# A change to a kernel

A Trainium2 kernel in raw Bass. Each change is traced through the code before it is run; then its result is given, and at the end why.

## The inputs

From the reference program:

~~~python
D_MODEL = 1024
BATCH = 1
SEQ = 256
DEPTH = 2
DEC_BATCH = 8
DEC_SEQ = 8
PAST_LEN = 1024
PAGE_SIZE = 128
N_A = DEPTH // 2
N_B = DEPTH - N_A
HEAD_DIM = 64
H_A = D_MODEL // HEAD_DIM
H_B = D_MODEL // HEAD_DIM
D_FF = ((8 * D_MODEL // 3 + 255) // 256) * 256
LORA_W = 64
LORA_A = 64
LORA_V = 32
LORA_G = 128
ATTN_BLOCK = 128
RMS_EPS = 1e-6
LNX_EPS = 64e-5
kernel_name = 'rwkv7_fox_yoco_macaron_step'
~~~

The reference program's inputs, by name, type and shape:

~~~text
x_prompt: float32 [1, 256, 1024]
x_sample: float32 [8, 8, 1024]
cache_k: float32 [80, 128, 16, 64]
cache_v: float32 [80, 128, 16, 64]
cache_logf: float32 [80, 128, 16]
state_wkv: float32 [1, 8, 16, 64, 64]
state_shift: float32 [1, 8, 1024]
page_table: int32 [8, 8]
ffn_norm: float32 [2, 2, 1024]
ffn_w_in: float32 [2, 2, 1024, 5632]
ffn_w_out: float32 [2, 2, 2816, 1024]
mix_norm: float32 [2, 1024]
rw_mu: float32 [1, 6, 1024]
rw_w_rkv: float32 [1, 3, 1024, 1024]
rw_w0: float32 [1, 1024]
rw_w1: float32 [1, 1024, 64]
rw_w2: float32 [1, 64, 1024]
rw_a0: float32 [1, 1024]
rw_a1: float32 [1, 1024, 64]
rw_a2: float32 [1, 64, 1024]
rw_v0: float32 [0, 1024]
rw_v1: float32 [0, 1024, 32]
rw_v2: float32 [0, 32, 1024]
rw_g1: float32 [1, 1024, 128]
rw_g2: float32 [1, 128, 1024]
rw_k_k: float32 [1, 1024]
rw_k_a: float32 [1, 1024]
rw_r_k: float32 [1, 16, 64]
rw_lnx_w: float32 [1, 1024]
rw_lnx_b: float32 [1, 1024]
rw_w_o: float32 [1, 1024, 1024]
kv_norm: float32 [1024]
w_kv: float32 [1024, 2048]
k_norm: float32 [64]
w_f: float32 [1024, 16]
b_f: float32 [16]
fox_w_q: float32 [1, 1024, 1024]
fox_q_norm: float32 [1, 64]
fox_w_o: float32 [1, 1024, 1024]
~~~

## The kernel

This version passes the check below. Parts that the changes do not touch are left out, as marked.

~~~python
from contextlib import ExitStack
import numpy as np
import concourse.bass as bass
from concourse import mybir
P = 128
D = 1024
DT = D // P
TP, BS, TS = 256, 8, 64
T = TP + TS
QS = TS // BS
H, HD = 16, 64
HP = H // 2
# ... lines 13 to 15 left out
PAGES = PAST // PAGE
C = 64
CHUNKS = T // C
# ... lines 19 to 25 left out
I32 = mybir.dt.int32
# ... lines 27 to 32 left out
def plan_tiles():
    first, owner = {}, []
    def add(name, n, who="d"):
        first[name] = len(owner)
        owner.extend(who * n if len(who) == 1 else who)
# ... lines 38 to 63 left out
    def inverse(n):
        for lv in levels(n):
            add(f"Z{n}_{lv}", 2, "a")
            if n and lv == 1:
                add(f"yc{n - 1}", 1, "a")
# ... lines 69 to 74 stand in the diff
            if n and lv == 2:
                add(f"rep{n - 1}", 4)
    add("Ga0", 2)
# ... lines 78 to 82 left out
    for c in range(CHUNKS):
# ... lines 84 to 88 left out
        if n < CHUNKS:
            add(f"Gb{n}", 2)
            add(f"tokV{n}", 1, "a")
# ... lines 92 to 104 stand in the diff
        add(f"SS{p}", 2, "a")
        if p == 0:
# ... lines 107 to 169 left out
def levels(c):
    return [1, 2, 3, 4, 5] if c < CHUNKS - 1 else [1, 2]
def const_arrays():
    i = np.arange(P)
    head, tok = i // C, i % C
# ... lines 175 to 180 left out
    m["center"] = np.eye(P) - same / HD
    m["eye2"] = tok[:, None] == np.arange(C)[None, :]
# ... lines 183 to 192 stand in the diff
    chunk_mask[:, TP::QS] = 0
    m["chunk"] = chunk_mask
    seq_mask = np.ones((P, T))
# ... lines 196 to 221 left out
def build(nc, A, O):
    first, owner = plan_tiles()
# ... lines 224 to 227 left out
    freed = {"d": [0], "a": [0]}
# ... lines 229 to 241 left out
    with ExitStack() as ctx:
        def sb(name, shape, dt=F32):
            return ctx.enter_context(nc.sbuf_tensor(name, shape, dt))
        sems = {}
        def S(name):
            if name not in sems:
                sems[name] = ctx.enter_context(nc.semaphore(name))
            return sems[name]
# ... lines 250 to 252 left out
                nc.sbuf_tensor("arena", [P, 11 * TW], F32) as arena, nc.sbuf_tensor("extra", [P, 2048], F32) as extra:
# ... lines 254 to 264 left out
        ps = ctx.enter_context(nc.psum_tensor("ps", [P, 8, 512], F32))
# ... lines 266 to 274 left out
        def K(name):
            return const[:, at[name][0]:at[name][1]]
# ... lines 277 to 279 left out
        ident, ones, pair = K("ident"), K("ones"), K("pair")
# ... lines 281 to 313 left out
        tile_done = S("tile_done")
        dve_freed = S("dve_freed_bank")
        act_freed = S("act_freed_bank")
        def bank(t, n=512, rows_=P):
            return ps[0:rows_, t % 8, 0:n]
# ... lines 319 to 328 left out
        def part(s, hi):
            slot, k, _ = slabs[s]
# ... lines 331 to 344 left out
        def buf(j, n=1):
            if j < 5:
                x = xn_f[:, j * 512:(j + n) * 512]
            elif j < 21:
                x = ring[:, (j - 5) // 8, (j - 5) % 8 * 512:((j - 5) % 8 + n) * 512]
            else:
                x = extra[:, (j - 21) * 512:(j - 21 + n) * 512]
            return x.rearrange("p (m c) -> p m c", m=HP)
        X_, D_, W_ = (buf(j) for j in (0, 3, 4))
        Z_ = sb("Z", [P, 512])[:, :].rearrange("p (m c) -> p m c", m=HP)
        center_r = sb("center_r", [P, P], F32R)[:, :]
        def by_head(j, n):
            x = buf(j, n)
            return x.rearrange("p m c -> p (m c)").rearrange("p (h c) -> p h c", h=H)
# ... lines 359 to 372 stand in the diff
        halves_of = [slice(0, HD), slice(HD, P)]
        def S0_(b):
            return A_(6 + b % 2)[:, :, b // 2 * C:(b // 2 + 1) * C]
# ... lines 376 to 383 left out
        Bc, Kc, Vc = ([x[:, c] for c in range(CHUNKS)] for x in by_chunk)
# ... lines 385 to 398 left out
        V_BUFFERS = 11
# ... lines 400 to 409 left out
        def k_page_in(b, j):
            G = b * PAGES + j
            return S(f"k_page{G % K_BUFFERS}"), 16 * (G // K_BUFFERS + 1)
        def v_page_in(b, j):
            if b < BS - 1:
                G = b * PAGES + j
# ... lines 416 to 431 left out
        upto = Z_.rearrange("p m c -> p (m c)")[:, 0:P]
        FT_, LF = extra[0:H, 0:T], extra[0:H, T:2 * T]
        lw = [extra[0:H, (2 + j) * T:(3 + j) * T] for j in range(4)]
# ... lines 435 to 446 stand in the diff
        P_TURNED = [(out_bank + n) % 8 for n in (6, 7)]
# ... lines 448 to 453 left out
        def states_stored(eng):
            for j in range(3):
                eng.wait_ge(S(f"state_out{j}"), 16 * len(range(j, HP, 3)))
        block = ctx.enter_context(nc.Block())
        @block.sync
        def _(sp):
            free_at = [None] * SLOTS
            def load(slot, pieces, frees):
                if free_at[slot]:
                    sp.wait_ge(*free_at[slot])
                for dst, src in pieces:
                    sp.dma_start(dst, src).then_inc(S(f"slab{slot}"), 16)
# ... lines 466 to 475 left out
            def load_dense(name, G=None):
                for q in range(4):
                    s = first_slab[name] + q
                    load_slab(s, cols(dense[name], 0, DT, 256 * q, 256))
                    free_after(s, tile_done, tl(name, 2 * q + 1) + 1)
                    if G is not None:
                        group_page(G + q)
            def load_ffn(n, between=None, G=None):
# ... lines 484 to 542 left out
            def store_states(p):
                sp.wait_ge(act_freed, freed["a"][first[f"SS{p}"] + 2])
# ... lines 545 to 561 left out
            free_after(s, tile_done, first["wo"] + DT)
# ... lines 563 to 570 stand in the diff
            def load_k(b, j):
                G = b * PAGES + j
# ... lines 573 to 576 left out
            def load_v(b, j):
                if b == BS - 1:
                    sp.wait_ge(S("page_turned"), b * PAGES + j + 1)
                elif b * PAGES + j >= V_BUFFERS:
# ... lines 581 to 586 stand in the diff
            sp.wait_ge(S("k_grouped"), 16 * BS * PAGES)
            for q in range(2):
# ... lines 589 to 596 stand in the diff
            for j in range(4):
# ... lines 598 to 606 left out
            def keys(G0, G1):
                for G in range(G0, G1):
                    load_k(G // PAGES, G % PAGES)
# ... lines 610 to 626 left out
            for i in range(6):
                t, g, j = first["y"] + i, i % 3, i // 3
                sp.wait_ge(*((act_freed, freed["a"][t + 1]) if i % 2 else (dve_freed, freed["d"][t + 1])))
                dst = O["y_prompt"][0, g * P:(g + 1) * P] if g < 2 else O["y_sample"].rearrange("b t d -> (b t) d")
# ... lines 631 to 634 left out
        def _(pe):
            def begin(t):
                if t >= 8:
                    who = owner[t - 8]
                    pe.wait_ge({"d": dve_freed, "a": act_freed}[who], freed[who][t - 7])
            def end(mm):
                mm.then_inc(tile_done, 1)
# ... lines 642 to 648 left out
            def dve_done(t):
                pe.wait_ge(dve_freed, freed["d"][t + 1])
            def act_done(t):
                pe.wait_ge(act_freed, freed["a"][t + 1])
# ... lines 653 to 885 left out
            for k in range(DT):
                pe.wait_ge(S("gate_mixed"), k + 1)
                mm = pe.matmul(bank(t, T), g1[:, k, :], xn[:, k, :], start=(k == 0), stop=(k == DT - 1))
            end(mm)
            mixed_gemm("v", 2, 3)
            def states_in(c):
                for b in (2 * c, 2 * c + 1):
                    t = first[f"state_in{c}"] + b % 2
                    begin(t)
                    pe.wait_ge(S(f"state_in{b % 2}"), 16 * (b // 2 + 1))
                    for p in range(HP):
                        mm = pe.transpose(ps[:, t % 8, p * HD:(p + 1) * HD],
                                          state_in[b % 2][0:HD, p * P:(p + 1) * P], ident[0:HD, 0:HD])
                    end(mm)
            def halves(name, body, *waits):
                for hf in range(2):
                    t = first[name] + hf
                    begin(t)
                    for w in waits:
                        w(hf)
                    for q in range(4):
                        mm = body(4 * hf + q, t % 8, q)
                    end(mm)
            def mmul(out, lhsT, rhs, start=True, stop=True):
                return pe.matmul(out, lhsT, rhs, start=start, stop=stop)
            def both(out, lhsT, rhs, start=True, stop=True):
                for pr in halves_of:
                    mm = pe.matmul(out(pr), lhsT(pr), rhs(pr), start=start, stop=stop)
                return mm
            def o(b_, q, n=C, off=0):
                return lambda pr: ps[pr, b_, q * n + off:q * n + off + C]
            def o_wide(b_, q):
                return lambda pr: ps[pr, b_, q * P:(q + 1) * P].rearrange("p (s c) -> p s c", s=2)
            def at_(x, p, c0=0):
                return lambda pr: x[pr, p, c0:c0 + C]
            def eye2(pr):
# ... lines 922 to 936 left out
            def tokens(name, src, c):
                t = first[f"tok{name}{c}"]
                begin(t)
                x = src.rearrange("p m c -> p (m c)")
                for j in range(4):
                    mm = pe.transpose(ps[:, t % 8, j * P:(j + 1) * P], x[:, j * P:(j + 1) * P], ident)
                end(mm)
# ... lines 944 to 953 left out
            def bonus_totals(c):
                t = first[f"bo{c}"]
                begin(t)
                pe.wait_ge(S("rk_ready"), c + 1)
                end(mmul(bank(t).rearrange("p (m c) -> p m c", m=HP), pair, chunk(bonus, c)))
# ... lines 959 to 966 left out
            def spread(c):
                pe.wait_ge(S("y_rn"), c + 1)
                for g in range(4):
# ... lines 970 to 972 left out
                    for j in range(2):
                        mm = mmul(ps[:, t % 8, j * C:(j + 1) * C], K(f"rep{j}")[r, :], rn_[r, :])
                    end(mm)
            def own_state(hf):
# ... lines 977 to 983 stand in the diff
                        for j in range(2):
                            cc, to = p * T + TP + (4 * g + j) * QS, q * P + g * C + j * QS
                            for e, pr in enumerate(halves_of):
# ... lines 987 to 991 left out
                                if (q, g, j) == (3, 1, 1):
                                    end(mm)
# ... lines 994 to 1021 stand in the diff
                        spread(c - 1)
            def sample_tokens(p, x, src):
                t = first[f"SS{p}"]
                uv = BK[p % 2][:, 1 - x]
                for g in range(2):
                    for e in range(2):
                        r = slice(64 * e + 32 * g, 64 * e + 32 * g + 32)
# ... lines 1029 to 1061 left out
            for c in range(CHUNKS):
                n, two = c + 1, c % 2
                sample = n == CHUNKS
# ... lines 1065 to 1078 left out
                halves(f"X{c}", solve_rhs,
# ... lines 1080 to 1082 left out
                       dve_done(first[f"S{c - 1}"] + hf if c else first[f"G{'ab'[hf]}{c}"] + 1))
                if not sample:
# ... lines 1085 to 1091 stand in the diff
                        begin(t)
                        for q in range(4):
# ... lines 1094 to 1114 left out
                if not sample:
# ... lines 1116 to 1119 left out
                    halves(f"S{c}", lambda p, b_, q: heads(b_, q, lambda h_: BK_tok[two][:, h_, :],
                                                          lambda h_: UV[two][:, h_, :], p, True),
                           lambda hf: act_done(first[f"tokK{c}"]),
                           lambda hf: act_done(first[f"U{c}"] + hf))
                else:
# ... lines 1125 to 1138 stand in the diff
                    sample_values(p)
                sample_removals(p)
# ... lines 1141 to 1481 left out
        def _(act):
            def filled(t):
                act.wait_ge(tile_done, t + 1)
# ... lines 1485 to 1630 left out
            def copy_halves(name, dst):
                for hf in range(2):
                    filled(first[name] + hf)
                    act.activation(dst[:, 4 * hf:4 * hf + 4, :],
                                   bank(first[name] + hf, 256).rearrange("p (m c) -> p m c", m=4), ACT.Copy
                                   ).then_inc(act_freed, 1)
            def copy_tokens(name, to):
                t = first[name]
                filled(t)
                for i, rows_ in enumerate(halves_of):
                    x = ps[rows_, t % 8, :].rearrange("p (q e c) -> p q e c", q=4, e=2)
                    for e in range(2):
                        ins = act.activation(to(i, e), x[:, :, e, :], ACT.Copy)
                ins.then_inc(act_freed, 1)
            def own_half(dst):
                return lambda i, e: dst[halves_of[e], 2 * i + e:H:4, :]
            def other_half(dst):
                return lambda i, e: dst[halves_of[1 - e], 2 * i + e:H:4, :]
            def by_pair(dst):
                return lambda i, e: dst[halves_of[e], i:HP:2, :]
            def copy_removals(c):
                def bank_half(hf, e):
                    return ps[halves_of[1 - e], (first[f"U{c}"] + hf) % 8, 0:256].rearrange("p (m c) -> p m c", m=4)
                for hf in range(2):
                    filled(first[f"U{c}"] + hf)
                    for e in range(2):
                        ins = act.activation(UV[c % 2][halves_of[1 - e], 8 * hf + e:8 * hf + 8:2, :], bank_half(hf, e),
                                             ACT.Copy)
                    ins.then_inc(S("removals") if c == CHUNKS - 1 else act_freed, 1)
                if c == CHUNKS - 1:
                    for hf in range(2):
# ... lines 1662 to 1680 stand in the diff
                yc = bank(t).rearrange("p (m c) -> p m c", m=HP)
                act.activation(y_sq[c], yc, ACT.Square).then_inc(S("y_sq"), 1)
                act.activation(chunk(Yf, c), yc, ACT.Copy).then_inc(act_freed, 1)
            def deviation(c):
                filled(first[f"var{c}"])
                act.activation(rn_, bank(first[f"var{c}"], C), ACT.Sqrt, bias=eps_ln, scale=1.0 / HD
                               ).then_inc(act_freed, 1)
# ... lines 1688 to 1692 left out
            def wo_high(c):
                act.wait_ge(S("wo_raw"), c + 1)
                act.activation(chunk(AR_(3), c), chunk(Yf, c), ACT.Copy).then_inc(S("wo_hi"), 1)
            def own_state(hf):
                for e, pr in enumerate(halves_of):
                    t = first[f"own_state{hf}"] + e
                    filled(t)
                    for x, rows_ in enumerate(halves_of):
                        src = ps[rows_, t % 8, :].rearrange("p (y s x c) -> p s y x c", s=2, x=2, c=2 * QS)
                        dst = own_TY[pr, :, 4 * hf:4 * hf + 4, :].rearrange("p s m (g x c) -> p s (m g) x c", g=2, x=2)
                        ins = act.activation(dst[:, :, :, x, :], src[:, :, :, x, :], ACT.Copy)
# ... lines 1704 to 1722 stand in the diff
            for m in range(DT):
                filled(first["g2"] + m)
                act.activation(gf[:, m, :], bank(first["g2"] + m, T), ACT.Copy).then_inc(act_freed, 1)
# ... lines 1726 to 1750 stand in the diff
                    hi(first_slab["wo"])
            act.wait_ge(S("wkv_prompt_out"), 32)
            for p in range(HP):
                if p >= 3:
                    act.wait_ge(S(f"state_out{p % 3}"), 16 * (p // 3))
                for g in range(2):
                    t = first[f"SS{p}"] + g
                    filled(t)
                    act.activation(state_out[p % 3][:, g * 256:(g + 1) * 256], bank(t, 256), ACT.Copy).then_inc(act_freed, 1)
# ... lines 1760 to 1771 left out
            act.wait_ge(dve_freed, freed["d"][first["wo"] + DT])
            act.activation(wf_hi, w_f, ACT.Copy).then_inc(S("wf_hi"), 1)
# ... lines 1774 to 1955 left out
        def _(dve):
            steps = [0]
            def link(ins):
                steps[0] += 1
                ins.then_inc(S("dve_step"), 1)
                dve.wait_ge(S("dve_step"), steps[0])
            def filled(t):
                dve.wait_ge(tile_done, t + 1)
            def free(ins, n=1):
                ins.then_inc(dve_freed, n)
            TT, TS_, STT, CP = dve.tensor_tensor, dve.tensor_scalar, dve.scalar_tensor_tensor, dve.tensor_copy
# ... lines 1967 to 2205 left out
            dve.wait_ge(dve_freed, freed["d"][first["kk_rep"] + DT])
            Ep, Em = A_(6), A_(9)
            r_k = par[:, row_of["rw_r_k"] // P, row_of["rw_r_k"] % P:row_of["rw_r_k"] % P + DT]
            def scan_inputs(cs):
                n = cs.stop - cs.start
# ... lines 2211 to 2267 stand in the diff
                              ).then_inc(S("D_ready"), 1)
            def bonus_out(c):
                t = first[f"bo{c}"]
                filled(t)
                free(TT(chunk(bonus, c), bank(t).rearrange("p (m c) -> p m c", m=HP), Vc[c], ALU.mult))
            def inverse_deviation(c):
                dve.wait_ge(act_freed, freed["a"][first[f"var{c}"] + 1])
                dve.reciprocal(rn_, rn_).then_inc(S("y_rn"), 1)
            def scaled(c):
# ... lines 2277 to 2281 left out
                dve.wait_ge(dve_freed, freed["d"][first[f"rep{c}"] + 4])
                dve.sem_inc(S("y_scaled"), 4)
            def gated(c):
                y = chunk(Yf, c)
                dve.wait_ge(S("y_affine"), DT * c + DT)
                link(TT(y, y, chunk(bonus, c), ALU.add))
                TT(y, y, chunk(gf, c), ALU.mult).then_inc(S("wo_raw"), 1)
            def wo_low(c):
                dve.wait_ge(S("wo_hi"), c + 1)
                low(chunk(AR_(9), c), chunk(Yf, c), chunk(AR_(3), c)).then_inc(S("wo_split"), 1)
            def scale_states(hf):
                filled(first[f"own_state{hf}"] + 1)
                for j in range(2):
                    x = A_(6 + j)[:, 4 * hf:4 * hf + 4, 0:4 * C].rearrange("p m (g c) -> p m g c", c=C)
                    w = Ef[:, 4 * hf:4 * hf + 4, TP + QS * j + QS - 1:T:2 * QS].unsqueeze(3).to_broadcast([P, 4, 4, C])
# ... lines 2297 to 2333 stand in the diff
            inverse(0)
            for c in range(CHUNKS):
                n, two = c + 1, c % 2
                sample = n == CHUNKS
# ... lines 2338 to 2343 stand in the diff
                        hs = slice(4 * hf, 4 * hf + 4)
                        wc = Ef[:, hs, (c + 1) * C - 1:(c + 1) * C].to_broadcast([P, 4, C])
                        if c == 0:
                            free(TT(S_[n % 2][:, hs, :], four(t), wc, ALU.mult))
# ... lines 2348 to 2354 stand in the diff
                        filled(t)
                        hs = slice(4 * hf, 4 * hf + 4)
                        dve.wait_ge(act_freed, freed["a"][first[f"own_state{hf}"] + 2])
# ... lines 2358 to 2375 stand in the diff
                        for dst, src in ((B_last, Bc[n]), (K_last, Kc[n])):
# ... lines 2377 to 2383 stand in the diff
            inverse_deviation(CHUNKS - 1)
# ... lines 2385 to 2693 left out
            dve.wait_ge(dve_freed, freed["d"][first["down3"] + DT])
# ... lines 2695 to 2700 left out
        def _(pool):
# ... lines 2702 to 2708 left out
            pool.wait_ge(dve_freed, freed["d"][first["shift_out"] + 2])
            rows_sh = arena[0:BS + 1, 3 * TW:3 * TW + D]
            pool.dma_start(O["shift_prompt"].rearrange("n b d -> (n b) d"), rows_sh[0:1, :]).then_inc(S("shift_stored"), 16)
            pool.dma_start(O["shift_sample"].rearrange("n b d -> (n b) d"), rows_sh[1:BS + 1, :]).then_inc(S("shift_stored"), 16)
            def state_in_(b):
                if b >= 2:
                    pool.wait_ge(tile_done, first[f"state_in{b // 2 - 1}"] + b % 2 + 1)
                pool.dma_start(state_in[b % 2][0:HD, :].rearrange("p (g j) -> p g j", g=H),
                               A["state_wkv"][0, b].rearrange("g i j -> i g j")).then_inc(S(f"state_in{b % 2}"), 16)
# ... lines 2718 to 2739 stand in the diff
                               W_[e * HD:(e + 1) * HD, :, :]).then_inc(S("wkv_prompt_out"), 16)
            pool.wait_ge(tile_done, first[f"Y{CHUNKS - 2}"] + 2)
            def masked(name, j, src, p):
                pool.tensor_tensor(BK[p % 2][:, j, :, :], src[:, p, :].unsqueeze(1).to_broadcast([P, 4, C]),
                                   K("quarter").unsqueeze(2).to_broadcast([P, 4, C]), ALU.mult).then_inc(S(name), 1)
            pool.wait_ge(act_freed, freed["a"][first[f"tokK{CHUNKS - 1}"] + 1])
            for p in range(HP):
                if p >= 2:
                    pool.wait_ge(tile_done, first[f"SS{p - 2}"] + 2)
                masked("K_masked", 1, K_sample, p)
                masked("B_masked", 0, B_sample, p)
            for name, src in (("v", v_tok), ("k", k_tok)):
                for g in range(3):
                    t = first[name + "_tok"] + 2 * g + 2
                    pool.wait_ge(*((dve_freed, freed["d"][t]) if name == "k" else (act_freed, freed["a"][t])))
                    if g < 2:
                        dst = O[name + "_prompt"][0, g * P:(g + 1) * P].rearrange("t h d -> t (h d)")
                    else:
                        dst = O[name + "_sample"].rearrange("b t h d -> (b t) (h d)")
                    pool.dma_start(dst, src[0:P if g < 2 else TS, g, :]).then_inc(S(name + "_stored"), 16)
# ... lines 2760 to 2834 left out
def kernel(**inputs):
# ... lines 2836 to 2846 left out
    for name, shape in _OUTS:
        O[name] = nc.dram_tensor("out_" + name, shape, F32, kind="ExternalOutput").ap()
# ... lines 2849 to 2851 left out
~~~

## The check

Each version is built for the chip and then run in the instruction-level simulator with its race detector on. The run must end, and the outputs must be finite and agree with the reference within bounds. A version can fail by a data race, a semaphore race, a deadlock, NaN or inf, wrong values, a read of memory that it has not written, or a refusal by the build. The simulator fills memory that was never written with NaN and refuses most reads of bytes that still belong to an earlier tile.

## Change 1, to the kernel above

~~~diff
--- before.py
+++ after.py
@@ -69,6 +69,12 @@
             if n == CHUNKS - 1:
                 add(f"own_state{lv - 1}", 2, "a")
                 add(f"tok{'BK'[lv - 1]}{n}", 1, "a")
+            elif n and lv in (2, 3):
+                add(f"tok{'BK'[lv - 2]}{n}", 1, "a")
+            elif n and lv == 4:
+                add(f"state_in{n - 1}", 2, "a")
+            elif n and lv == 5:
+                add(f"bo{n - 1}", 1)
             add(f"DD{n}_{lv}", 2)
             if n and lv == 1:
                 add(f"var{n - 1}", 1, "a")
@@ -92,13 +98,10 @@
             add(f"S{c}", 2)
         add(f"Y{c}", 2)
         if n < CHUNKS:
-            if n < CHUNKS - 1:
-                add(f"tokB{n}", 1, "a")
-                add(f"tokK{n}", 1, "a")
-            add(f"state_in{c}", 2)
             if n == CHUNKS - 1:
+                add(f"state_in{c}", 2, "a")
                 add("wkv_prompt", 2)
-            add(f"bo{c}", 1)
+                add(f"bo{c}", 1)
             inverse(n)
     c = CHUNKS - 1
     for p in range(HP):
@@ -183,10 +186,11 @@
     ch = np.arange(C)[None, :]
     for kind, seq in (("p", True), ("s", s // QS == ch // QS)):
         m["gram_" + kind] = np.concatenate([(s < ch) & seq, (s <= ch) & seq], 1)
-        m["first_" + kind] = (s + 1 == ch) & (ch % 2 == 1) & seq
-    for lv in range(1, 6):
+    half = np.arange(C // 2)[None, :]
+    m["first"] = s == 2 * half
+    for lv in range(1, 5):
         b = 2 ** lv
-        m[f"join{lv}"] = (s // (2 * b) == ch // (2 * b)) & (s // b % 2 == 0) & (ch // b % 2 == 1)
+        m[f"join{lv}"] = (s // (2 * b) == half // b) & (s // b % 2 == 1)
     m["later"] = i[:, None] > i[None, :]
     chunk_mask = np.ones((P, T))
     chunk_mask[:, 0:TP:C] = 0
@@ -359,14 +363,13 @@
         G = [by_head(5, 4), by_head(9, 4)]
         UV, BK_tok = [by_head(13, 2), by_head(1, 2)], [by_head(15, 2), by_head(17, 2)]
         K_sample, B_sample, U_sample = buf(15), buf(16), buf(1)
-        join_, DT_, S_ = [buf(19), buf(20)], [buf(21), buf(22)], [buf(23), buf(24)]
+        DT_, S_ = [buf(21), buf(22)], [buf(23), buf(24)]
         own_TY = G[1].rearrange("p h c -> p (h c)")[:, 0:1024].rearrange("p (s m c) -> p s m c", s=2, m=HP)
         own_T, own_Y = own_TY[:, 0, :, :], own_TY[:, 1, :, :]
         BK = [G[1].rearrange("p h c -> p (h c)")[:, (j + 2) * 512:(j + 3) * 512].rearrange(
             "p (e b i) -> p e b i", e=2, b=4) for j in range(2)]
         B_last, K_last = DT_[1], S_[1]
         state_out = [x.rearrange("p m c -> p (m c)") for x in (X_, Z_, D_)]
-        LR1 = [W_ if c else X_ for c in range(CHUNKS)]
         y_sq = [W_ if c == CHUNKS - 1 else X_ for c in range(CHUNKS)]
         rn_ = rs[:, 0:C]
         state_in = [slot_(2)[:, SLAB + j * D:SLAB + (j + 1) * D] for j in range(2)]
@@ -435,12 +438,14 @@
         nF = extra_r[:, 1664:2048]
         head_pick = extra_r[:, 608:608 + H]
         FIRST_CONST = at["ones"][1]
-        join_count, turn_count = {}, {}
+        turn_count = {}
         for c in range(CHUNKS):
             for lv in levels(c):
-                join_count[c, lv] = len(join_count)
-                if lv != levels(c)[-1]:
-                    turn_count[c, lv] = len(turn_count) + 1
+                if lv < 5:
+                    turn_count[c, lv] = 2 * len(turn_count) + 1
+        def even_blocks(x, lv):
+            return x[..., 0:C // 2] if lv == 5 else x.rearrange(
+                "p (g e b) -> p g e b" if len(x.shape) == 2 else "p m (g e b) -> p m g e b", e=2, b=2 ** lv)[..., 0, :]
         out_bank = first["fo"] % 8
         SCORES = [[(out_bank + 2 * j + n) % 8 for n in range(2)] for j in range(2)]
         FOX, OUT = (out_bank + 4) % 8, (out_bank + 5) % 8
@@ -563,8 +568,6 @@
             load_ffn(1, None, 32)
             load_dense("kk", 60)
             load_dense("vv", 0)
-            load_ffn(2)
-            load_dense("q")
             def page_of(b, j):
                 G = b * PAGES + j
                 return sp.value_load(pt_sb[0:1, G:G + 1], min_val=0, max_val=A["cache_k"].shape[0] - 1)
@@ -581,6 +584,10 @@
                     sp.wait_ge(S("v_page_free"), b * PAGES + j - V_BUFFERS + 1)
                 sp.dma_start(v_page(b, j), A["cache_v"][bass.ds(page_of(b, j), 1)].rearrange("a t h d -> (a t) (h d)")
                              ).then_inc(v_page_in(b, j)[0], 16)
+            for j in range(V_BUFFERS - PAGES):
+                load_v(1, j)
+            load_ffn(2)
+            load_dense("q")
             sp.wait_ge(tile_done, first["down2"] + DT)
             for j in range(PAGES):
                 load_v(0, j)
@@ -589,8 +596,6 @@
                 sp.wait_ge(tile_done, first["q"] + 2 * q + 2)
                 for j in range(4 * q, 4 * q + 4):
                     load_k(j // PAGES, j % PAGES)
-            for j in range(V_BUFFERS - PAGES):
-                load_v(1, j)
             for j in range(4, 8):
                 load_k(1, j)
             sp.wait_ge(tile_done, first["q"] + DT)
@@ -977,7 +982,7 @@
                 t = first[f"own_state{hf}"]
                 for e in range(2):
                     begin(t + e)
-                dve_done(first[f"state_in{CHUNKS - 2}"] + 1)
+                act_done(first[f"state_in{CHUNKS - 2}"] + 1)
                 for q in range(4):
                     p = 4 * hf + q
                     for g in range(2):
@@ -994,28 +999,47 @@
             def own_pairs(pr, cc):
                 return own[pr, :, cc:cc + 3 * QS].rearrange("p s (x i) -> p s x i", i=QS)[:, :, 0::2, :]
             def inverse(c):
-                lvs = levels(c)
-                DT = DT_[c % 2]
-                for n_lv, lv in enumerate(lvs):
-                    join = join_[join_count[c, lv] % 2]
-                    halves(f"Z{c}_{lv}", lambda p, b_, q: both(o(b_, q), at_(join, p), at_(D_, p)),
-                           lambda hf: pe.wait_ge(S("join_ready"), join_count[c, lv] + 1),
-                           lambda hf: dve_done(first[f"DD{c}_{lvs[n_lv - 1]}"] + hf) if n_lv else
-                           pe.wait_ge(S("D_ready"), c + 1))
+                lvs, two = levels(c), c % 2
+                DT = DT_[two]
+                def narrow(b_, q, pr, rows_=HD):
+                    return ps[pr.start:pr.start + rows_, b_, q * 32:q * 32 + 32]
+                def removed(lv):
+                    def body(p, b_, q):
+                        for i, pr in enumerate(halves_of):
+                            out, d = narrow(b_, q, pr), even_blocks(D_[pr, p, :], lv)
+                            if lv < 5:
+                                out = out.rearrange("p (g b) -> p g b", b=2 ** lv)
+                            mm = pe.matmul(out, G[two][pr, 2 * p + 1 - i, 0:C], d, start=True, stop=True)
+                        return mm
+                    return body
+                def joined(p, b_, q):
+                    for pr in halves_of:
+                        mm = pe.matmul(narrow(b_, q, pr), DT[pr, p, :], Z_[pr, p, 0:32], start=True, stop=True)
+                    return mm
+                def joined_turned(p, b_, q):
+                    for pr in halves_of:
+                        mm = pe.matmul(narrow(b_, q, pr, 32), Z_[pr, p, 0:32], DT[pr, p, 32:C], start=True, stop=True)
+                    return mm
+                for lv in lvs:
+                    if lv == 1:
+                        pe.wait_ge(S("D_ready"), c + 1)
+                    halves(f"Z{c}_{lv}", removed(lv),
+                           lambda hf: dve_done(first[f"DD{c}_{lv - 1}"] + hf if lv > 1 else first[f"Gb{c}"] + 1))
                     if c and lv == 1:
                         centred(c - 1)
                     if c == CHUNKS - 1:
                         own_state(lv - 1)
                         pe.wait_ge(S("last_ready"), lv)
                         tokens("BK"[lv - 1], (B_last, K_last)[lv - 1], c)
-                    if n_lv:
-                        pe.wait_ge(S("DT_turned"), turn_count[c, lvs[n_lv - 1]])
-                    if lv != lvs[-1]:
-                        halves(f"DD{c}_{lv}", lambda p, b_, q: both(o(b_, q), at_(DT, p), at_(Z_, p)),
-                               lambda hf: act_done(first[f"Z{c}_{lv}"] + hf))
-                    else:
-                        halves(f"DD{c}_{lv}", lambda p, b_, q: both(o(b_, q), at_(Z_, p), at_(DT, p)),
-                               lambda hf: act_done(first[f"Z{c}_{lv}"] + hf))
+                    elif c and lv in (2, 3):
+                        tokens("BK"[lv - 2], (Bc, Kc)[lv - 2][c], c)
+                    elif c and lv == 4:
+                        states_in(c - 1)
+                    elif c and lv == 5:
+                        bonus_totals(c - 1)
+                    halves(f"DD{c}_{lv}", joined_turned if lv == 5 else joined,
+                           lambda hf: act_done(first[f"Z{c}_{lv}"] + hf),
+                           lambda hf: pe.wait_ge(S("DT_turned"), turn_count[c, lv - 1] + hf) if lv > 1 else None)
                     if c and lv == 1:
                         variance(c - 1)
                     if c and lv == 2:
@@ -1085,7 +1109,8 @@
                     grams("a", n)
                 halves(f"U{c}", lambda p, b_, q: both(o(b_, q), at_(DT_[two], p), at_(X_, p)),
                        lambda hf: act_done(first[f"X{c}"] + hf),
-                       lambda hf: dve_done(first[f"DD{c}_{levels(c)[-1]}"] + hf))
+                       lambda hf: pe.wait_ge(S("DT_turned"), turn_count[c, levels(c)[-1]] + hf) if sample else
+                       dve_done(first[f"DD{c}_{levels(c)[-1]}"] + hf))
                 def outputs_of_state():
                     for hf in range(2):
                         t = first[f"Y{c}"] + hf
@@ -1125,14 +1150,11 @@
                     sample_values(0)
                 outputs_of_chunk()
                 if not sample:
-                    if n < CHUNKS - 1:
-                        tokens("B", Bc[n], n)
-                        tokens("K", Kc[n], n)
-                    states_in(c)
                     if n == CHUNKS - 1:
+                        states_in(c)
                         halves("wkv_prompt", lambda p, b_, q: both(o(b_, q), at_(S_[n % 2], p), eye2),
                                lambda hf: dve_done(first[f"S{c}"] + hf))
-                    bonus_totals(c)
+                        bonus_totals(c)
                     inverse(n)
             for p in range(HP):
                 if p:
@@ -1662,19 +1684,20 @@
                         for e in range(2):
                             ins = act.activation(U_sample[halves_of[e], 4 * hf:4 * hf + 4, :], bank_half(hf, e), ACT.Copy)
                         ins.then_inc(act_freed, 1)
-            def copy_removal_products(c):
-                if c == 1:
-                    act.wait_ge(S("rk_ready"), 1)
-                elif c:
-                    act.wait_ge(S("join_ready"), join_count[c - 1, levels(c - 1)[-1]] + 1)
-                    act.wait_ge(S("DT_ready"), c)
+            def unit_blocks(c):
+                act.activation(DT_[c % 2], K("eye2").unsqueeze(1).to_broadcast([P, HP, C]), ACT.Copy
+                               ).then_inc(S("DT_unit"), 1)
+            def copy_removed(c, lv):
                 for hf in range(2):
-                    for e in range(2):
-                        act.wait_ge(dve_freed, freed["d"][first[f"G{'ab'[hf]}{c}"] + e + 1])
-                        pr = halves_of[1 - e]
-                        ins = act.activation(LR1[c][pr, 4 * hf:4 * hf + 4, :],
-                                             G[c % 2][pr, 8 * hf + e:8 * hf + 8:2, 0:C], ACT.Copy)
-                ins.then_inc(S("LR1_ready"), 1)
+                    t = first[f"Z{c}_{lv}"] + hf
+                    filled(t)
+                    act.activation(Z_[:, 4 * hf:4 * hf + 4, 0:32], bank(t, 128).rearrange("p (m c) -> p m c", m=4),
+                                   ACT.Copy).then_inc(act_freed, 1)
+            def copy_states(c):
+                for b in (2 * c, 2 * c + 1):
+                    t = first[f"state_in{c}"] + b % 2
+                    filled(t)
+                    act.activation(S0_(b), bank(t).rearrange("p (m i) -> p m i", m=HP), ACT.Copy).then_inc(act_freed, 1)
             def centred(c):
                 t = first[f"yc{c}"]
                 filled(t)
@@ -1704,19 +1727,26 @@
                     ins.then_inc(act_freed, 1)
             def inverse(c):
                 for lv in levels(c):
-                    copy_halves(f"Z{c}_{lv}", Z_)
+                    copy_removed(c, lv)
                     if c and lv == 1:
                         centred(c - 1)
                     if c == CHUNKS - 1:
                         own_state(lv - 1)
                         copy_tokens(f"tok{'BK'[lv - 1]}{c}", by_pair((B_sample, K_sample)[lv - 1]))
+                    elif c and lv == 2:
+                        copy_tokens(f"tokB{c}", other_half(BK_tok[c % 2]))
+                    elif c and lv == 3:
+                        copy_tokens(f"tokK{c}", own_half(BK_tok[c % 2]))
+                    elif c and lv == 4:
+                        copy_states(c - 1)
                     if c and lv == 1:
                         deviation(c - 1)
                     if c and lv == 4:
                         affine(c - 1, 0, 4)
                     if c and lv == 5:
                         affine(c - 1, 4)
-            copy_removal_products(0)
+            unit_blocks(0)
+            unit_blocks(1)
             copy_tokens("tokB0", other_half(BK_tok[0]))
             copy_tokens("tokK0", own_half(BK_tok[0]))
             copy_tokens("tokV0", own_half(UV[0]))
@@ -1726,25 +1756,23 @@
             inverse(0)
             for c in range(CHUNKS):
                 n = c + 1
-                if c == 0:
-                    act.wait_ge(S("join_ready"), join_count[0, levels(0)[-1]] + 1)
                 copy_halves(f"X{c}", X_)
                 copy_removals(c)
+                if c + 2 < CHUNKS:
+                    unit_blocks(c + 2)
                 if c == CHUNKS - 1:
                     affine(c - 1)
                 if n < CHUNKS:
-                    copy_removal_products(n)
                     copy_tokens(f"tokV{n}", own_half(UV[n % 2]))
                     for hf in range(2):
                         filled(first[f"Y{c}"] + hf)
                         act.activation(chunk(AR_(3), c)[:, 4 * hf:4 * hf + 4, :],
                                        bank(first[f"Y{c}"] + hf, 256).rearrange("p (m c) -> p m c", m=4), ACT.Copy
                                        ).then_inc(S("y_hi"), 1)
-                    if n < CHUNKS - 1:
-                        copy_tokens(f"tokB{n}", other_half(BK_tok[n % 2]))
-                        copy_tokens(f"tokK{n}", own_half(BK_tok[n % 2]))
                     if c:
                         wo_high(c - 1)
+                    if n == CHUNKS - 1:
+                        copy_states(c)
                     inverse(n)
                 if n == CHUNKS - 1:
                     filled(first[f"state_in{c}"] + 1)
@@ -2211,57 +2239,64 @@
                 v = {nm: x[:, :, cs] for nm, x in dict(A=Af, R=Rf, a=aa, E=Ef, Em=Em, Ep=Ep, bo=bonus).items()}
                 v["B"], v["K"] = Bc[cs.start // C], Kc[cs.start // C]
                 rk = r_k.unsqueeze(2).to_broadcast([P, DT, n])
-                def keys():
+                def removed_keys():
                     link(TT(v["A"], v["A"], v["K"], ALU.mult))
+                def scaled_keys():
                     link(TT(v["K"], v["K"], v["B"], ALU.mult))
                 def removal():
                     link(TT(v["B"], v["A"], v["a"], ALU.mult))
+                def removal_decayed():
                     link(TT(v["B"], v["B"], v["Em"], ALU.mult))
                 def bonuses():
                     link(TT(v["bo"], v["R"], v["K"], ALU.mult))
+                def bonuses_scaled():
                     TT(v["bo"], v["bo"], rk, ALU.mult).then_inc(S("rk_ready"), 1)
-                def decayed():
+                def removed_decayed():
                     link(STT(v["A"], v["A"], -1.0, v["Ep"], ALU.mult, ALU.mult))
-                    TT(v["K"], v["K"], v["Em"], ALU.mult)
+                def keys_decayed():
+                    link(TT(v["K"], v["K"], v["Em"], ALU.mult))
                 def receptance():
                     link(TT(v["R"], v["R"], v["E"], ALU.mult))
                     dve.sem_inc(S("scan_in"), 1)
-                return [keys, removal, bonuses, decayed, receptance]
-            keys, removal, bonuses, decayed, receptance = scan_inputs(slice(0, C))
+                return {1: [removed_keys, scaled_keys], 2: [removal], 3: [removal_decayed, bonuses],
+                        4: [bonuses_scaled, removed_decayed], 5: [keys_decayed, receptance]}
+            steps_0 = scan_inputs(slice(0, C))
             dve.wait_ge(S("k_scale"), DT)
             dve.wait_ge(act_freed, freed["a"][tl("r", DT - 1) + 1])
-            keys()
+            for step in steps_0[1]:
+                step()
             dve.wait_ge(S("decays"), 3)
-            removal()
+            for step in (*steps_0[2], steps_0[3][0]):
+                step()
             lo(first_slab["v"] + 2)
             lo(first_slab["v"] + 3)
             v_out(1)
             filled(first["g1"])
             TT(W_, Rf[:, :, 0:C], Kc[0], ALU.mult)
-            decayed()
-            receptance()
+            for step in (steps_0[4][1], *steps_0[5]):
+                step()
             v_out(2)
             v_out(3)
             def four(t, n=C):
                 return bank(t, 4 * n).rearrange("p (q c) -> p q c", q=4)
             def over(x, n=4):
-                return x.unsqueeze(1).to_broadcast([P, n, x.shape[1]])
+                return x.unsqueeze(1).to_broadcast([x.shape[0], n, x.shape[1]])
             def masked(c, mask):
+                dve.wait_ge(S("DT_unit"), c + 1)
                 for j in range(4):
                     hf, e = j // 2, j % 2
-                    t = first[f"G{'ab'[hf]}{c}"] + e
+                    t, pr = first[f"G{'ab'[hf]}{c}"] + e, halves_of[1 - e]
                     filled(t)
+                    ins = dve.copy_predicated(DT_[c % 2][pr, 4 * hf:4 * hf + 4, 1:C:2], over(K("first")[pr, :]).bitcast(I32),
+                                              four(t, P)[pr, :, 1:C:2])
+                    if j == 3:
+                        ins.then_inc(S("DT_ready"), 1)
                     free(TT(G[c % 2][:, 8 * hf + e:8 * hf + 8:2, :], four(t, P), over(K(mask)), ALU.mult))
             def copied(name, dst):
                 for hf in range(2):
                     t = first[name] + hf
                     filled(t)
                     free(CP(dst[:, 4 * hf:4 * hf + 4, :], four(t)))
-            def first_blocks(c):
-                kind = "s" if c == CHUNKS - 1 else "p"
-                dve.wait_ge(S("LR1_ready"), c + 1)
-                link(TT(DT_[c % 2], LR1[c], over(K("first_" + kind), HP), ALU.mult))
-                TT(DT_[c % 2], DT_[c % 2], over(K("eye2"), HP), ALU.add).then_inc(S("DT_ready"), 1)
             def diagonal(c):
                 dve.wait_ge(S("DT_ready"), c + 1)
                 dve.transpose(D_.rearrange("p m c -> p (m c)"), DT_[c % 2].rearrange("p m c -> p (m c)")
@@ -2297,37 +2332,43 @@
                     TT(x, x, w, ALU.mult).then_inc(S("S0_scaled"), 1)
             def inverse(c):
                 lvs = levels(c)
-                following = scan_inputs(slice((c + 1) * C, (c + 2) * C)) if c + 1 < CHUNKS else []
+                following = scan_inputs(slice((c + 1) * C, (c + 2) * C)) if c + 1 < CHUNKS else {}
+                DT2 = DT_[c % 2]
                 dve.wait_ge(S("D_ready"), c + 1)
                 for lv in lvs:
-                    last = lv == lvs[-1]
-                    dst = DT_[c % 2] if last else D_
                     for hf in range(2):
-                        t = first[f"DD{c}_{lv}"] + hf
+                        t, hs = first[f"DD{c}_{lv}"] + hf, slice(4 * hf, 4 * hf + 4)
                         filled(t)
-                        hs = slice(4 * hf, 4 * hf + 4)
-                        free(TT(dst[:, hs, :], four(t), dst[:, hs, :], ALU.add))
-                    dve.wait_ge(dve_freed, freed["d"][first[f"DD{c}_{lv}"] + 2])
-                    if not last:
-                        dve.transpose(DT_[c % 2].rearrange("p m c -> p (m c)"), D_.rearrange("p m c -> p (m c)")
-                                      ).then_inc(S("DT_turned"), 1)
-                    if following:
-                        following[lv - 1]()
+                        if lv == 5:
+                            for r0 in (0, HD):
+                                rows_ = slice(r0, r0 + 32)
+                                ins = CP(DT2[rows_, hs, 32:C], ps[rows_, t % 8, 0:P].rearrange("p (q c) -> p q c", q=4))
+                            free(ins)
+                            continue
+                        link(dve.copy_predicated(
+                            even_blocks(D_[:, hs, :], lv),
+                            over(K(f"join{lv}")).bitcast(I32).rearrange("p q (g b) -> p q g b", b=2 ** lv),
+                            bank(t, P).rearrange("p (q g b) -> p q g b", q=4, b=2 ** lv)))
+                        dve.sem_inc(dve_freed, 1)
+                        dve.transpose(DT2[:, hs, :].rearrange("p m c -> p (m c)"),
+                                      D_[:, hs, :].rearrange("p m c -> p (m c)")).then_inc(S("DT_turned"), 1)
                     if c and lv == 1:
                         inverse_deviation(c - 1)
+                    for step in following.get(lv, ()):
+                        step()
                     if c and lv == 2:
                         scaled(c - 1)
                     if c == CHUNKS - 1:
                         scale_states(lv - 1)
-                    if c >= 2 and lv == 2:
+                    if c >= 2 and lv == (2 if c == CHUNKS - 1 else 4):
                         wo_low(c - 2)
                 if c == 1:
                     dve.wait_ge(act_freed, freed["a"][first["g2"] + DT])
                 if c and c < CHUNKS - 1:
+                    bonus_out(c - 1)
                     gated(c - 1)
             link(CP(center_r, K("center")))
             masked(0, "gram_p")
-            first_blocks(0)
             TT(bonus[:, :, 0:C], W_, r_k.unsqueeze(2).to_broadcast([P, DT, C]), ALU.mult
                ).then_inc(S("rk_ready"), 1)
             diagonal(0)
@@ -2338,6 +2379,7 @@
                 kind = "s" if n == CHUNKS - 1 else "p"
                 if not sample:
                     masked(n, "gram_" + kind)
+                    diagonal(n)
                     for hf in range(2):
                         t = first[f"S{c}"] + hf
                         filled(t)
@@ -2348,7 +2390,6 @@
                         else:
                             link(TT(S_[n % 2][:, hs, :], four(t), S_[two][:, hs, :], ALU.add))
                             free(TT(S_[n % 2][:, hs, :], S_[n % 2][:, hs, :], wc, ALU.mult))
-                    first_blocks(n)
                 if sample:
                     for hf in range(2):
                         t = first[f"Y{c}"] + hf
@@ -2358,18 +2399,12 @@
                         free(TT(chunk(Yf, c)[:, hs, :], four(t), own_Y[:, hs, :], ALU.add))
                     lo(first_slab["wo"])
                 else:
-                    diagonal(n)
                     for hf in range(2):
                         hs = slice(4 * hf, 4 * hf + 4)
                         dve.wait_ge(S("y_hi"), 2 * c + hf + 1)
                         free(TT(chunk(AR_(9), c)[:, hs, :], four(first[f"Y{c}"] + hf),
                                 chunk(AR_(3), c)[:, hs, :].bitcast(F32), ALU.subtract))
-                    for b in (2 * c, 2 * c + 1):
-                        t = first[f"state_in{c}"] + b % 2
-                        filled(t)
-                        free(CP(S0_(b), bank(t).rearrange("p (m i) -> p m i", m=HP)))
                     if n == CHUNKS - 1:
-                        dve.wait_ge(S("join_ready"), join_count[n, levels(n)[-1]] + 1)
                         copied("wkv_prompt", W_)
                         filled(first[f"Y{c}"] + 1)
                         wl = Ef[:, :, TP + QS - 1:T:QS].unsqueeze(3).to_broadcast([P, HP, BS, QS])
@@ -2377,7 +2412,7 @@
                             TT(dst.rearrange("p m (b q) -> p m b q", b=BS),
                                src.rearrange("p m (b q) -> p m b q", b=BS), wl, ALU.mult
                                ).then_inc(S("last_ready"), 1)
-                    bonus_out(c)
+                        bonus_out(c)
                     inverse(n)
             bonus_out(CHUNKS - 1)
             gated(CHUNKS - 2)
@@ -2718,22 +2753,9 @@
             pool.wait_ge(tile_done, tl("v", DT - 1) + 1)
             state_in_(0)
             state_in_(1)
-            def joins(c, lvs):
-                pool.wait_ge(S("LR1_ready"), c + 1)
-                for lv in lvs:
-                    k = join_count[c, lv]
-                    if k >= 2:
-                        before = next(x for x in join_count if join_count[x] == k - 2)
-                        pool.wait_ge(tile_done, first[f"Z{before[0]}_{before[1]}"] + 2)
-                    pool.tensor_tensor(join_[k % 2], LR1[c], K(f"join{lv}").unsqueeze(1).to_broadcast([P, HP, C]),
-                                       ALU.mult).then_inc(S("join_ready"), 1)
-            for c in range(CHUNKS):
-                joins(c, levels(c)[:2])
-                if c:
-                    if c < CHUNKS - 1:
-                        state_in_(2 * c)
-                        state_in_(2 * c + 1)
-                joins(c, levels(c)[2:])
+            for c in range(1, CHUNKS - 1):
+                state_in_(2 * c)
+                state_in_(2 * c + 1)
             pool.wait_ge(dve_freed, freed["d"][first["wkv_prompt"] + 2])
             for e in range(2):
                 pool.dma_start(O["wkv_prompt"][0, 0].rearrange("(m e) i j -> e i m j", e=2)[e],
~~~

### Trace

1. Hunks in order.
- Tile plan: tokB/tokK move inside `inverse(n)`, and for n < CHUNKS - 1 so do state_in and bo. state_in changes owner from "d" to "a".
- Constants: one `first` mask and `join1..4`, 32 columns wide.
- Buffers: `join_` (19, 20) and `LR1` go.
- Counters: `turn_count` now steps by 2, one per half. `even_blocks` is new.
- sync: K/V page loads reordered.
- PE: `own_state` waits on ACT. `inverse` uses G directly, with 32-column outputs. U's waits change.
- ACT: `unit_blocks` (DT_, semaphore `DT_unit`), `copy_removed` (Z_), `copy_states` (S0_).
- DVE: scan steps split, `masked` fills DT_ by predicated copy, `inverse` uses predicated copies, `diagonal(n)` is earlier, `bonus_out` moves.
- Pool: join products go; state loads remain.

2. Algebra of the levels. `first` is `s == 2 * half`, applied to columns `1:C:2`, so entry (2h, 2h+1) of DT is filled over a unit diagonal. `join{lv}` picks odd block rows and even block columns. For lv=4, b=16: `half // 16` is 0 or 1 and s//32 is 0 or 1, which is consistent. The diagonal 32x32 blocks are complete after level 4. At level 5, `joined_turned` gives Z^T times DT[:,32:64], a [32,32] block for rows 0:32 and columns 32:64 of DT. The CP writes `DT2[rows_, hs, 32:C]`, the same block. The sample sequences have 8 tokens, so levels 1 and 2 suffice. Values agree.

3. Head mapping. `masked` copies from `pr = halves_of[1 - e]` of bank e, heads `8*hf+e::2`. The matmul reads `G[two][pr, 2 * p + 1 - i, 0:C]`. With i = 1-e the head is 2p+e. It matches the old LR1 slices. Predicated-copy shapes are [64,4,32] for output, mask and data. The mask is a bitcast float 1.0, nonzero as an integer.

4. `turn_count`, by hand. With T=320 there are 5 chunks. Chunks 0 to 3 contribute levels 1 to 4; chunk 4 contributes 1 and 2. (0,1)=1, (0,2)=3, (0,4)=7, (1,1)=9, (4,1)=33, (4,2)=35. Each level raises `DT_turned` twice, so hf 0 needs the odd value and hf 1 the next. The final total is 36, equal to `turn_count[4,2]+1` in U4. No shortage.

5. DT_ reuse. `unit_blocks(c + 2)` follows `copy_removals(c)`, which waits for both U{c} tiles, the last readers of DT_[c%2] by PE. It runs for c=0,1,2. `DT_unit` reaches 5, and `masked(n)` needs n+1. B_last shares DT_[1], but chunk 4 uses DT_[0]. What occupies `extra` before `unit_blocks(0)` and `unit_blocks(1)` is in lines left out.

6. S0_ now written by ACT, while `Ep = A_(6)` shares it. `copy_states(c-1)` in `inverse(c)` writes columns of chunk c-1, whose Ep was read by DVE two inverses earlier, or in `steps_0` for chunk 0. PE's later waits on DVE order that before the state_in tile. `own_state` waits `act_done(first[f"state_in{CHUNKS - 2}"] + 1)`, and `scale_states` waits for own_state's tile. Closed.

7. PE order against the plan in `inverse(1)`, level 5: Z, then bo0, then DD1_5. Both lists agree. Does DVE free in that order? DVE's level loop frees DD1_5 twice, and only after the loop comes
`bonus_out(c - 1)`.
Let the count before bo0 be X. The plan makes X+1 mean bo0, X+2 and X+3 the DD halves. The machine reaches X+1 and X+2 with the DD halves and X+3 with bo0. A reuse of bo0's bank, `begin(t+8)`, can therefore pass early.

8. Which tile is t+8? After DD at t+1,t+2 PE issues X1 (t+3,t+4), `grams("a", 2)` (t+5,t+6 if Ga has two, as Ga0 does), and U1 (t+7,t+8). U1's hf 1 also waits `dve_done(first DD + 1)`, value X+3, reached only after bo0 is freed. Hf 0 waits X+2, after both DD halves. The reordering is covered on that count, though the plan lines for X and Ga are left out.

9. What stands next to the moved `bonus_out`? At the end of DVE's `inverse(c)`, for c = 1, 2, 3:
`bonus_out(c - 1)`
`gated(c - 1)`.
The first issues `free(TT(chunk(bonus, c), bank(t)..., Vc[c], ALU.mult))`, writing `chunk(bonus, c-1)` and raising only `dve_freed`. `gated` waits `S("y_affine")` and issues `link(TT(y, y, chunk(bonus, c), ALU.add))`, reading the same bytes.

10. Does any wait cover that pair? `link` waits after its own instruction, not before. For c=1 the `act_freed` wait on g2 precedes `bonus_out`. `y_affine` is raised by ACT's `affine(c-1, 0, 4)` and `affine(c-1, 4)`, which run in ACT's inverse levels 4 and 5. They use the scaled deviations from level 2 and, in what is printed, nothing dependent on bo's product. No `dve_freed` wait stands between. The scan steps' links come earlier, inside the level loop. For c=1 the write is bonus columns 0:64 and the next DVE datapath instruction reads columns 0:64.

11. Is engine order enough? The Trainium skill's VectorE page states that the DRAIN does not make a same-engine read-after-write safe, and measured stale tails with no semaphore between two consecutive ops. The kernel treats it so throughout: `link` on dependent pairs and `DT_ready` before `diagonal`. Before the change, `bonus_out(c)` was followed by all of `inverse(c + 1)`, with `dve_freed` self-waits after every DD level, before `gated(c)`. Those self-waits and the distance are both gone. The tail `bonus_out(CHUNKS - 1)`, `gated(CHUNKS - 2)` touches different chunks.

12. Other new DVE pairs. Each predicated copy in `inverse` is linked before its transpose. `keys_decayed` is linked. The two level-5 CPs write disjoint rows and the second frees. `masked` writes DT_ in disjoint pieces, with DT_ready on the last, after which `diagonal` reads. These close.

13. Pool and sync. Pool's state_in_(2..7) waits for the earlier transposes; state_in0 is in PE's inverse(1) and Pool's loads for chunk 1 are consumed in inverse(2), so no cycle. The page reordering issues `load_v(1, j)` earlier, for three pages if PAGES is 8; their slots are defined in left-out lines.

14. Weighing. The unordered write and read of `chunk(bonus, c-1)` occurs on every run, first at c=1. The dve_freed order mismatch is masked by U's wait, and the early writes to `extra` cannot be judged. The forecast is a data race on bonus reported by the detector.

Verdict before the run: it fails with a data race (chance of passing: 13 in 100).

### Result

The version failed with a data race.

~~~text
RaceCondition: Single-core race (core 0)
READ(arena) without proper synchronization with prior op WRITE(arena) which is DVE instruction #387, but this READ is only synchronized with DVE instructions through #386.
Prior Instruction I-15022 : DVE TensorTensor wait:S[tile_done]>=194 out=[dt.float32@arena_set+2560:[[28160, 128], [320, 8], [1, 64]]] in=[dt.float32@ps_set+512:[[4096, 128], [1, 512]], dt.float32@arena_set+12800:[[28160, 128], [1, 512]]] op=AluOpType.mult  update:S[dve_freed_bank]++1
Current Instruction I-15024 : DVE TensorTensor wait:S[y_affine]>=8 out=[dt.float32@arena_set+23040:[[28160, 128], [320, 8], [1, 64]]] in=[dt.float32@arena_set+23040:[[28160, 128], [320, 8], [1, 64]], dt.float32@arena_set+2560:[[28160, 128], [320, 8], [1, 64]]] op=AluOpType.add  update:S[dve_step]++1
~~~

## Trying a fix

Steps 9 to 11 found it. Write #387 (I-15022, raising `dve_freed_bank`) is `bonus_out(0)`; the read I-15024 is the add in `gated(0)`, with `y_affine` at 8. Both name arena_set+2560; synchronization reaches only #386. The product must complete before `gated` starts, best supplied inside `bonus_out`.

~~~diff
--- before.py
+++ after.py
@@ -2305,5 +2305,6 @@
                 t = first[f"bo{c}"]
                 filled(t)
-                free(TT(chunk(bonus, c), bank(t).rearrange("p (m c) -> p m c", m=HP), Vc[c], ALU.mult))
+                link(TT(chunk(bonus, c), bank(t).rearrange("p (m c) -> p m c", m=HP), Vc[c], ALU.mult))
+                dve.sem_inc(dve_freed, 1)
             def inverse_deviation(c):
                 dve.wait_ge(act_freed, freed["a"][first[f"var{c}"] + 1])
~~~

`link` makes the Vector engine wait for the bonus product before `gated` can read it, at c = 1, 2 and 3 alike. The bank is still freed exactly once, after completion, so `dve_freed` keeps its totals, and the link waits on nothing but its own instruction. No cycle arises. The remaining risk is a fault that this one hid: the free order of bo and DD, or buffer reuse resting on left-out lines. The first looks covered by the waits of U. Chance of passing: 80 in 100.

The patched version passed the check.

The run confirms the bonus pair, and no second fault showed; the patched version was not run on a chip. The patch cures the fault and keeps the whole change. `link` also holds DVE after `bonus_out(CHUNKS - 2)` and `bonus_out(CHUNKS - 1)`, where the next instructions need no such wait. Another place is `gated`, waiting for `freed["d"]` of the level-5 DD plus 2; the planned count of bo comes too early there.

## Why change 1 failed

The deciding rule behind the message: on the Vector engine a same-engine read needs a wait or an explicit drain that covers the write. Before the change, the `dve_freed` waits after each DD level protected the pair. The Trainium skill's VectorE page agrees that DRAIN does not make it safe. Its measured stale cases are a scalar operand and a tile's tail; this read streams 512 elements in writing order, so harm on a chip is unclear.

The trace in hindsight. The forecast was right, and steps 9 to 11 decided it. Recounted, these hold: `turn_count` 1, 3, 7, 9, 33, 35 with 36 raises, and `DT_unit` reaching 5.

Step 7's order mismatch is real and stands in the patched version too: the level-5 DD halves still free before bo, while the plan lists bo first. The new `link` does not change that order. Step 8's cover holds as far as printed, since U1's second half waits for X+3.

Steps 5, 8 and 13 rested partly on left-out lines: earlier tenants of `extra`, the plan positions of X and Ga, and page slots. The run of the patched version met no fault there in the simulator.

To carry over. When a DVE producer is moved next to its DVE consumer, check for a wait between them that covers the producer. If the wait uses a cumulative count, check in the issued order that the count cannot be met without the producer's own increment or one ordered after it; where the planned order differs, an earlier increment can meet the planned count.
